# A change to a kernel

A Trainium2 kernel in Tile for eight cores. Each change is traced through the code before it is run; then its result is given, and at the end why.

## The inputs

From the reference program:

~~~python
D_MODEL = 1024
BATCH = 1
SEQ = 512
DEPTH = 1
CONV_WIDTH = D_MODEL // 2
CONV_KERNEL = 31
N_HEADS = 8
HEAD_DIM = 64
ATT_WIDTH = N_HEADS * HEAD_DIM
N_BRANCH = 2
D_FF = -(-8 * D_MODEL // (3 * 256)) * 256
IN_COLS = 2 * CONV_WIDTH + 3 * ATT_WIDTH + N_BRANCH * D_MODEL
Q_BLOCK = 128
EPS = 1e-6
FOX_HEADS = 8
FOX_WIDTH = FOX_HEADS * HEAD_DIM
DIFF_HEADS = 4
DIFF_QK_DIM = 64
DIFF_V_DIM = 2 * DIFF_QK_DIM
DIFF_WIDTH = DIFF_HEADS * DIFF_V_DIM
MIX_WIDTH = FOX_WIDTH + DIFF_WIDTH
D_FF_2 = ((8 * D_MODEL + 767) // 768) * 256
BLOCK_Q = 128
NEG_INF = -1e30
SPLIT_SIZES = (
    FOX_WIDTH,
    FOX_WIDTH,
    FOX_WIDTH,
    FOX_HEADS,
    2 * DIFF_HEADS * DIFF_QK_DIM,
    2 * DIFF_HEADS * DIFF_QK_DIM,
    DIFF_WIDTH,
)
IN_WIDTH = sum(SPLIT_SIZES)
_drawn_inputs = setup_float32
def setup_float32(seed=0):
    out = dict(first_inputs(seed))
    for name, value in second_inputs(seed + 1).items():
        if name != "x":
            out[name + "_2"] = value
    return out
def setup_float32(seed=0):
    import zlib
    import numpy as np
    out = dict(_drawn_inputs(seed))
    spreads = {}
    factors = {'pre_mix_g': 4.247,
     'post_mix_g': 4.002,
     'pre_ffn_g': 4.256,
     'post_ffn_g': 5.415,
     'conv_b': 4.513,
     'conv_ln_g': 7.31,
     'conv_ln_b': 7.859,
     'mix_norm_g_2': 4.346,
     'lambda_q1_2': 200.0,
     'lambda_k1_2': 4.554,
     'lambda_q2_2': 84.72,
     'lambda_k2_2': 23.272,
     'diff_norm_g_2': 24.225,
     'ffn_norm_g_2': 5.349,
     'final_norm_g_2': 23.182}
    for name, (base, spread) in spreads.items():
        noise = np.random.default_rng([zlib.crc32(name.encode()), seed]).standard_normal(out[name].shape)
        drawn = base * np.exp(spread * noise) if base else spread * noise
        out[name] = __import__('jax').numpy.asarray(drawn.astype(out[name].dtype))
    for name, factor in factors.items():
        out[name] = (out[name] * factor).astype(out[name].dtype)
    return out
def setup_inputs():
    return {k: jnp.asarray(v).astype(jnp.bfloat16) for k, v in setup_float32(0).items()}
~~~

## The kernel

This version passes the check below.

~~~python
import contextlib
import ml_dtypes
import numpy as np
from concourse import bass, mybir
BF = mybir.dt.bfloat16
H = mybir.dt.float16
F32 = mybir.dt.float32
A = mybir.ActivationFunctionType
OP = mybir.AluOpType
AX = mybir.AxisListType
G = [list(range(8))]
ALL = ("core_a", "core_b", "hbm")
EPS = 1e-6
NEG = -1e30
def input_shard_spec():
    return {
        "ada_w": (None, ALL, None),
        "c": (None, ALL),
        "conv_w": (None, None, ALL),
        "conv_b": (None, ALL),
        "w_ffn_out": (None, ALL, None),
        "b_forget_2": (None, ALL),
        "w_gate_2": (None, None, ALL),
        "w_up_2": (None, None, ALL),
        "w_down_2": (None, ALL, None),
    }
I32 = mybir.dt.int32
ET = mybir.EngineType
def _consts():
    b = ml_dtypes.bfloat16
    i = np.arange(128)
    up = lambda m: m.astype(np.float32)
    ident = np.eye(128, dtype=np.float32)
    ones = np.ones((128, 128), np.float32)
    negtri = -up(i[:, None] >= i[None, :])
    mask_s = np.where(i[:, None] >= i[None, :], NEG, 0.0)
    mask_q = np.where(i[None, :] > i[:, None], NEG, 0.0)
    id2 = 0.5 * up((i[:, None] % 64) == np.arange(64)[None, :])
    tri = up(i[:, None] <= i[None, :])
    cb = np.concatenate([negtri, -ones, mask_s, mask_q, tri, id2], 1).astype(b)
    t = np.arange(512, dtype=np.float64)
    kd = np.zeros((8, 2, 512), np.float16)
    for r in range(8):
        v = t * 2.0 ** (-2.0 * (r // 2 + 1))
        hi = v.astype(np.float16)
        kd[r, 0] = hi
        kd[r, 1] = v - hi.astype(np.float64)
    return ident.astype(b), cb, kd
def kernel(tc, ins, outs):
    nc = tc.nc
    out = outs[0]
    pid = nc.partition_id()
    id_np, cb_np, kd_np = _consts()
    id_d = nc.inline_tensor(id_np, name="c_id")
    cb_d = nc.inline_tensor(cb_np, name="c_cb")
    kd_d = nc.inline_tensor(kd_np, name="c_kd")
    order = {ET.PE, ET.Activation, ET.DVE, ET.Pool, ET.SP}
    with (
        tc.sbuf_pool(name="sb", bufs=1) as sb,
        tc.psum_pool(name="ps", bufs=8) as pp,
        contextlib.ExitStack() as region,
    ):
        region.enter_context(tc.manual_schedule(engines=order))
        V_, S_, P_, T_ = nc.vector, nc.scalar, nc.gpsimd, nc.tensor
        def T(name, shape, dt=BF, tag=None, bufs=1):
            return sb.tile(shape, dt, name=name, tag=tag or name, bufs=bufs)
        def bank(dt=F32):
            return pp.tile([128, 512 if dt == F32 else 1024], dt, tag="b", name="bank")
        def exch(pairs, **kw):
            with tc.collective(replica_groups=G, shared_outs=[o for o, _ in pairs], sems=len(pairs)) as cc:
                inc = [
                    cc.remote_dma_broadcast_einops(o, i, remote_sem=q, **kw) for q, (o, i) in zip(cc.sems, pairs)
                ]
                for q, n, (o, _) in zip(cc.sems, inc, pairs):
                    cc.wait_inc(q, n, acquire=[o])
        def lnexp():
            S_.preload_act_table_set("natural_log_exp_and_others")
        crow = T("crow", [1, 128])
        nc.sync.dma_start(out=crow[:], in_=ins["c"][0:1, :])
        ada = T("ada", [128, 6144], tag="ada")
        S_.dma_start(out=ada[:, 0:2048], in_=ins["ada_w"][0, :, 0:2048])
        ident = T("ident", [128, 128])
        nc.sync.dma_start(out=ident[:], in_=id_d[:, :])
        vecA = T("vecA", [64, 128])
        vecB = T("vecB", [64, 128])
        vo = {}
        def load_vecs(eng, tile, col, items):
            r0 = 0
            for name, rows in items:
                src = ins[name]
                d = tile[r0:r0 + rows, :]
                if name == "final_norm_g_2":
                    v = src[:].rearrange("(r c) -> r c", c=128)
                elif name in ("conv_ln_g", "conv_ln_b"):
                    v = src[0, :].rearrange("(r a p) -> a r p", r=8, a=4)
                    d = d.rearrange("a (r p) -> a r p", r=8)
                else:
                    v = src[0, :].rearrange("(r c) -> r c", c=128)
                eng.dma_start(out=d, in_=v)
                vo[name] = col + r0
                r0 += rows
        P_.memset(vecA[:], 0.0)
        xt = T("xt", [128, 4, 1024], tag="wo")
        xsrc = ins["x"][0].rearrange("(i p) d -> p i d", p=128)
        for i in range(4):
            (nc.sync if i % 2 else S_).dma_start(out=xt[:, i, :], in_=xsrc[:, i, :])
        load_vecs(P_, vecA, 0, [("ada_b", 48), ("pre_mix_g", 8)])
        w1 = T("w1", [128, 8, 320], tag="w1")
        w_in = ins["w_in"][0]
        src = w_in[:, 0:2560].rearrange("(k p) (j c) -> p k j c", p=128, j=5)
        for k in range(8):
            nc.sync.dma_start(
                out=w1[:, k, :].rearrange("p (j c) -> p j c", j=5), in_=src[:, k, :, bass.ds(pid * 64, 64)]
            )
        cwr = T("cwr", [33, 2, 64])
        P_.memset(cwr[:], 0.0)
        P_.memset(vecB[:], 0.0)
        for n, lo, hi in (("conv_w", 0, 31), ("conv_b", 32, 33)):
            src = ins[n][0] if n == "conv_w" else ins[n][0:1, :]
            P_.dma_start(out=cwr[lo:hi, :, :], in_=src.unsqueeze(1).to_broadcast([hi - lo, 2, 64]))
        wg1 = T("wg1", [128, 8, 256])
        cb = T("cb", [128, 704])
        nc.sync.dma_start(out=cb[:], in_=cb_d[:, :])
        for k in range(4):
            nc.sync.dma_start(
                out=wg1[:, 2 * k:2 * k + 2, :],
                in_=w_in[256 * k:256 * k + 256, 2560:4608].rearrange("(k p) c -> p k c", p=128)[
                    :, :, bass.ds(pid * 256, 256)
                ],
            )
        negtri, negones, mask_s, mask_q, tri = [cb[:, 128 * j:128 * j + 128] for j in range(5)]
        id2 = cb[:, 640:704]
        xs_tok = T("xs_tok", [64, 1024])
        nc.sync.dma_start(out=xs_tok[:], in_=ins["x"][0, bass.ds(pid * 64, 64), :])
        for j in range(8):
            lo = 2048 + 512 * j
            nc.sync.dma_start(out=ada[:, lo:lo + 512], in_=ins["ada_w"][0, :, lo:lo + 512])
        def rows(dst, src):
            for h in range(2):
                nc.sync.dma_start(out=dst[:, 512 * h:512 * h + 512], in_=src[:, 512 * h:512 * h + 512])
        wco = T("wco", [128, 4, 1024])
        wao = T("wao", [128, 4, 1024])
        for t, n in ((wco, "w_conv_out"), (wao, "w_att_out")):
            for a in range(4):
                src = ins[n][0].rearrange("(r a p) c -> a r p c", r=8, a=4)[a]
                for h in range(2):
                    z = slice(512 * h, 512 * h + 512)
                    nc.sync.dma_start(out=t[:, a, z], in_=src[:, :, z])
        wo = T("wo", [128, 8, 1024], tag="wo")
        for k in range(8):
            rows(wo[:, k, :], ins["w_o"][0, 128 * k:128 * k + 128, :])
        wf = T("wf", [128, 8, 2, 352])
        fsrc = ins["w_ffn_in"][0].rearrange("(k p) (j c) -> p k j c", p=128, j=2)
        for k in range(8):
            nc.sync.dma_start(out=wf[:, k, :, :], in_=fsrc[:, k, :, bass.ds(pid * 352, 352)])
        wd = T("wd", [128, 3, 1024], tag="wd")
        for m, q in enumerate((128, 128, 96)):
            rows(wd[0:q, m, :], ins["w_ffn_out"][0, 128 * m:128 * m + q, :])
        w2 = T("w2", [128, 8, 449], tag="w1")
        w_in2 = ins["w_in_2"][0].rearrange("(k p) c -> p k c", p=128)
        fj = w_in2[:, :, 0:1536].rearrange("p k (j c) -> p k j c", j=3)
        dj = w_in2[:, :, 1544:2568].rearrange("p k (j c) -> p k j c", j=2)
        for k in range(8):
            nc.sync.dma_start(
                out=w2[:, k, 0:192].rearrange("p (j c) -> p j c", j=3), in_=fj[:, k, :, bass.ds(pid * 64, 64)]
            )
            nc.sync.dma_start(
                out=w2[:, k, 193:321].rearrange("p (j c) -> p j c", j=2), in_=dj[:, k, :, bass.ds(pid * 64, 64)]
            )
        nc.sync.dma_start(out=w2[:, :, 192:193], in_=w_in2[:, :, 1536:1544][:, :, bass.ds(pid, 1)])
        nc.sync.dma_start(
            out=w2[:, :, 321:449], in_=w_in2[:, :, 2568:3080][:, :, bass.ds((pid // 2) * 128, 128)]
        )
        wo2 = T("wo2", [128, 8, 1024])
        for a in range(4):
            src = ins["w_out_2"][0, 0:512, :].rearrange("(r a p) c -> a r p c", r=8, a=4)[a]
            for h in range(2):
                z = slice(512 * h, 512 * h + 512)
                nc.sync.dma_start(out=wo2[:, a, z], in_=src[:, :, z])
        for a in range(4):
            rows(wo2[:, 4 + a, :], ins["w_out_2"][0, 512 + 128 * a:640 + 128 * a, :])
        wf2 = T("wf2", [128, 8, 2, 352], tag="ada")
        for k in range(8):
            for j, n in enumerate(("w_gate_2", "w_up_2")):
                nc.sync.dma_start(out=wf2[:, k, j, :], in_=ins[n][0, 128 * k:128 * k + 128, :])
        wd2 = T("wd2", [128, 3, 1024], tag="wd")
        for m, q in enumerate((128, 128, 96)):
            rows(wd2[0:q, m, :], ins["w_down_2"][0, 128 * m:128 * m + q, :])
        o1024 = T("o1024", [128, 128])
        o512 = T("o512", [128, 128])
        o128 = T("o128", [128, 128])
        ones = T("ones", [128, 128])
        zer = T("zer", [128, 512])
        V_.memset(zer[:], 0.0)
        V_.memset(ones[:], 1.0)
        epst = T("epst", [128, 1], F32)
        def warm(n):
            p = bank()
            for _ in range(n):
                T_.matmul(p[:], lhsT=zer[:, 0:128], rhs=zer[:], start=True, stop=True)
        warm(5)
        V_.memset(epst[:], EPS)
        V_.memset(o1024[:], 1.0 / 1024)
        V_.memset(o512[:], 1.0 / 512)
        V_.memset(o128[:], 1.0 / 128)
        lnexp()
        def rsqrt(dst, src, scale=1.0, bias=None):
            p = dst.shape[0]
            tmp = T("lnt", [128, 256], F32)
            t = tmp[0:p, 0:dst.shape[1]]
            S_.activation(out=t, in_=src, func=A.Ln, scale=scale, bias=epst[0:p, :] if bias is None else bias)
            S_.activation(out=dst, in_=t, func=A.Exp, scale=-0.5)
        U = T("U", [128, 560], H)
        P_.memset(U[:], 0.0)
        idh = T("idh", [128, 128], H)
        vT = T("vT", [128, 128], F32)
        pc_ = bank()
        T_.matmul(pc_[:, 0:1], lhsT=crow[:], rhs=ones[0:1, 0:1], start=True, stop=True)
        def V(name, n):
            return vT[:, vo[name]:vo[name] + n]
        ce = T("ce", [128, 2], F32)
        cact = T("cact", [128, 2])
        V_.tensor_scalar(out=ce[:, 0:1], in0=pc_[:, 0:1], scalar1=-1.0, scalar2=80.0, op0=OP.mult, op1=OP.min)
        S_.activation(out=ce[:, 0:1], in_=ce[:, 0:1], func=A.Exp)
        V_.tensor_scalar(out=ce[:, 0:1], in0=ce[:, 0:1], scalar1=1.0, scalar2=None, op0=OP.add)
        V_.reciprocal(ce[:, 0:1], ce[:, 0:1])
        V_.tensor_tensor(out=ce[:, 1:2], in0=ce[:, 0:1], in1=pc_[:, 0:1], op=OP.mult)
        V_.tensor_copy(cact[:, 0:1], ce[:, 1:2])
        V_.tensor_tensor(out=cact[:, 1:2], in0=ce[:, 1:2], in1=cact[:, 0:1], op=OP.subtract)
        V_.tensor_copy(idh[:], ident[:])
        modp = T("modp", [128, 48], F32)
        modr = [T("modr0", [128, 8, 16], F32), T("modr1", [128, 8, 32], F32)]
        mod = T("mod", [128, 48], F32)
        def ada_mm(n, lo, hi):
            p = bank()
            for m in range(lo, hi):
                T_.matmul(p[:, 2 * m:2 * m + 2], lhsT=ada[:, m * 128:(m + 1) * 128], rhs=cact[:], start=True, stop=True)
            V_.tensor_reduce(
                out=modp[:, lo:hi], in_=p[:, 2 * lo:2 * hi].rearrange("p (f t) -> p f t", t=2), axis=AX.X, op=OP.add
            )
            exch([(modr[n][:], modp[:, lo:hi])], repeat="R p f -> S p R f")
        def ada_fin(n, lo, hi):
            V_.tensor_reduce(
                out=mod[:, lo:hi], in_=modr[n][:].rearrange("p r f -> p f r"), axis=AX.X, op=OP.add
            )
            V_.tensor_tensor(out=mod[:, lo:hi], in0=mod[:, lo:hi], in1=V("ada_b", 48)[:, lo:hi], op=OP.add)
        ada_mm(0, 0, 16)
        sh1, sc1, ga1, sh2, sc2, ga2 = [mod[:, 8 * j:8 * j + 8] for j in range(6)]
        ss = T("ss", [128, 4, 2], F32)
        st = T("st", [128, 4], F32)
        rs = T("rs", [128, 4], F32)
        junk = T("junk", [128, 1024], tag="snd", bufs=4)
        dg = [T("dg%d" % i, [128, 128], H) for i in range(4)]
        warm_b = bank(BF)
        pcw = bank(BF)
        T_.transpose(pcw[:, 0:33], cwr[:].rearrange("p a b -> p (a b)"), ident[0:33, 0:33])
        warm(4)
        px = [bank() for _ in range(8)]
        def x_stat(i):
            S_.activation(out=junk[:, 0:512], in_=xt[:, i, 0:512], func=A.Square, accum_out=ss[:, i, 0:1])
            V_.tensor_tensor_reduce(
                out=junk[:, 512:1024], in0=xt[:, i, 512:1024], in1=xt[:, i, 512:1024], scale=1.0, scalar=0.0,
                op0=OP.mult, op1=OP.add, accum_out=ss[:, i, 1:2],
            )
            V_.tensor_tensor(out=st[:, i:i + 1], in0=ss[:, i, 0:1], in1=ss[:, i, 1:2], op=OP.add)
        def x_fin(i):
            rsqrt(rs[:, i:i + 1], st[:, i:i + 1], scale=1.0 / 1024)
            V_.tensor_scalar(out=dg[i][:], in0=idh[:], scalar1=rs[:, i:i + 1], scalar2=None, op0=OP.mult)
            for ft in range(8):
                T_.matmul(
                    px[ft][:, i * 128:(i + 1) * 128], lhsT=xt[:, i, ft * 128:(ft + 1) * 128], rhs=dg[i][:],
                    start=True, stop=True,
                )
        x_stat(0)
        x_stat(1)
        pv = warm_b
        T_.transpose(pv[:, 0:64], vecA[:], ident[0:64, 0:64])
        V_.tensor_copy(vT[:, 0:64], pv[:, 0:64])
        x_fin(0)
        x_stat(2)
        x_fin(1)
        x_stat(3)
        ada_fin(0, 0, 16)
        x_fin(2)
        x_fin(3)
        g1 = T("g1", [128, 8], F32)
        V_.scalar_tensor_tensor(out=g1[:], in0=sc1, scalar=1.0, in1=V("pre_mix_g", 8), op0=OP.add, op1=OP.mult)
        cwT = T("cwT", [128, 34], F32)
        V_.tensor_copy(cwT[:, 0:33], pcw[:, 0:33])
        wdg = T("wdg", [128, 8, 2, 64])
        P_.memset(wdg[64:128, 7, 1, :], 0.0)
        for h in range(2):
            for g in range(2):
                n = 8 - (h and g)
                P_.tensor_tensor(
                    out=wdg[64 * h:64 * h + 64, 0:n, g, :],
                    in0=id2[64 * h:64 * h + 64, :].unsqueeze(1).to_broadcast([64, n, 64]),
                    in1=cwT[64 * h:64 * h + 64, 16 * g + h:16 * g + h + 2 * n - 1:2].unsqueeze(2).to_broadcast(
                        [64, n, 64]
                    ),
                    op=OP.mult,
                )
        load_vecs(P_, vecB, 64, [
            ("post_mix_g", 8), ("pre_ffn_g", 8), ("post_ffn_g", 8), ("mix_norm_g_2", 8), ("ffn_norm_g_2", 8),
            ("conv_ln_g", 4), ("conv_ln_b", 4), ("diff_norm_g_2", 1), ("final_norm_g_2", 8),
        ])
        S_.preload_act_table_set("exp_and_others")
        hT = T("hT", [128, 8, 512], H, tag="h8", bufs=3)
        for ft in range(8):
            if ft % 2 == 0:
                S_.activation(
                    out=hT[:, ft, :], in_=px[ft][:], func=A.Identity, scale=g1[:, ft:ft + 1], bias=sh1[:, ft:ft + 1]
                )
            else:
                V_.tensor_scalar(
                    out=hT[:, ft, :], in0=px[ft][:], scalar1=g1[:, ft:ft + 1], scalar2=sh1[:, ft:ft + 1],
                    op0=OP.mult, op1=OP.add,
                )
        pu, pqk = bank(), bank()
        for k in range(8):
            for p, lo in ((pu, 0), (pqk, 128)):
                T_.matmul(p[:], lhsT=w1[:, k, lo:lo + 128], rhs=hT[:, k, :], start=(k == 0), stop=(k == 7))
        qT = T("qT", [64, 512], H)
        kT = T("kT", [64, 512], H)
        sg = T("sg", [64, 512], H)
        S_.activation(out=qT[:], in_=pqk[0:64, :], func=A.Copy, scale=0.125)
        V_.tensor_copy(kT[:], pqk[64:128, :])
        S_.activation(out=sg[:], in_=pu[64:128, :], func=A.Tanh, scale=0.5)
        S_.preload_act_table(A.Softplus)
        V_.scalar_tensor_tensor(out=U[0:64, 30:542], in0=sg[:], scalar=1.0, in1=pu[0:64, :], op0=OP.add, op1=OP.mult)
        V_.tensor_copy(U[64:128, 29:541], U[0:64, 30:542])
        pvv = bank()
        for j in range(4):
            for k in range(8):
                T_.matmul(
                    pvv[:, j * 64:(j + 1) * 64], lhsT=hT[:, k, j * 128:(j + 1) * 128], rhs=w1[:, k, 256:320],
                    start=(k == 0), stop=(k == 7),
                )
        zb = [None] * 4
        sp = [T("sp%d" % j, [128, 512], tag="sp", bufs=8) for j in range(4)]
        at = [T("at%d" % j, [128, 512], H, tag="sp", bufs=8) for j in range(4)]
        spl = [T("spl%d" % j, [128, 512], tag="rc", bufs=4) for j in range(4)]
        for j in (3, 2, 1, 0):
            zb[j] = bank()
            c0 = 128 * j
            T_.matmul(zb[j][:, c0:512], lhsT=kT[:, c0:c0 + 128], rhs=qT[:, c0:512], start=True, stop=False)
            T_.matmul(zb[j][:, c0:c0 + 128], lhsT=ident[:], rhs=mask_s, start=False, stop=True)
            sf32 = T("sf%d" % j, [128, 512], F32, tag="snd", bufs=4)
            S_.activation(out=sf32[:, c0:512], in_=zb[j][:, c0:512], func=A.Softplus)
            V_.tensor_copy(sp[j][:, c0:512], sf32[:, c0:512])
            V_.tensor_tensor(out=spl[j][:, c0:512], in0=sf32[:, c0:512], in1=sp[j][:, c0:512], op=OP.subtract)
        S_.preload_act_table_set("exp_and_others")
        pc, pc2 = bank(), pvv
        for m in range(8):
            lw = wdg[:, m, :, :].rearrange("p a b -> p (a b)")
            T_.matmul(pc[:], lhsT=lw, rhs=U[:, 2 * m:2 * m + 512], start=(m == 0), stop=(m == 7))
            T_.matmul(pc2[:, 256:272], lhsT=lw, rhs=U[:, 2 * m + 512:2 * m + 528], start=(m == 0), stop=(m == 7))
        vv = T("vv", [128, 4, 64], H)
        V_.tensor_copy(vv[:].rearrange("p a b -> p (a b)"), pvv[:, 0:256])
        su_ = T("su_", [64, 8, 64], H)
        cvb = T("cvb", [64, 512], F32, tag="snd", bufs=4)
        S_.activation(out=cvb[:, 0:496], in_=pc[64:128, 16:512], func=A.Identity, bias=cwT[64:128, 32:33])
        S_.activation(out=cvb[:, 496:512], in_=pc2[64:128, 256:272], func=A.Identity, bias=cwT[64:128, 32:33])
        V_.tensor_tensor(
            out=su_[:].rearrange("p s t -> p (s t)"), in0=pc[0:64, :], in1=cvb[:], op=OP.add
        )
        ru = T("ru", [128, 4, 64], H)
        exch([(ru[:], su_[:])], rearrange="R (a p) S f -> S (R p) a f", sizes={"a": 4})
        pxs = bank(BF)
        T_.transpose(pxs[:, 512:576], vecB[:], ident[0:64, 0:64])
        for ft in range(8):
            T_.transpose(pxs[:, ft * 64:ft * 64 + 64], xs_tok[:, ft * 128:(ft + 1) * 128], ident[0:64, 0:64])
        V_.tensor_copy(vT[:, 64:128], pxs[:, 512:576])
        hl = T("hl", [128, 8], F32)
        V_.tensor_scalar(out=hl[:, 0:8], in0=vT[:, vo["conv_ln_g"]:vo["conv_ln_g"] + 8], scalar1=0.5, scalar2=None, op0=OP.mult)
        for j in (3, 2, 1, 0):
            for i in range(3, j - 1, -1):
                for l, h in enumerate((spl, sp)):
                    T_.matmul(
                        zb[j][:, 128 * i:512], lhsT=negtri if i == j else negones, rhs=h[i][:, 128 * i:512],
                        start=False, stop=(i == j and l == 1), skip_group_check=True,
                    )
            S_.activation(out=at[j][:, 128 * j:512], in_=zb[j][:, 128 * j:512], func=A.Exp)
        sgate = T("sgate", [128, 8, 2, 64], H)
        rgate = T("rgate", [128, 8, 2, 64], H)
        def gate_mm(p, j, ks):
            for k in ks:
                T_.matmul(
                    p[:], lhsT=wg1[:, k, j * 128:(j + 1) * 128], rhs=hT[:, k, :], start=(k == 0), stop=(k == 7)
                )
        def gate_out(p, j):
            S_.activation(out=sgate[:, :, j, :], in_=p[:].rearrange("p (s t) -> p s t", s=8), func=A.Tanh, scale=0.5)
        def mean_of(p, src, w, nk):
            for k in range(nk):
                T_.matmul(p, lhsT=w[:], rhs=src[:, k, :], start=(k == 0), stop=(k == nk - 1))
        pg0, pg1 = bank(), bank()
        gate_mm(pg0, 0, range(4))
        po = bank()
        for j in range(4):
            T_.matmul(
                po[0:64, 128 * j:512], lhsT=vv[:, j, :], rhs=at[j][:, 128 * j:512], start=(j == 0), stop=(j == 3)
            )
        so = T("so", [64, 8, 64], H)
        V_.tensor_copy(so[:].rearrange("p s t -> p (s t)"), po[0:64, :])
        ro = T("ro", [128, 4, 64], H)
        exch([(ro[:], so[:])], rearrange="R (a p) S f -> S (R p) a f", sizes={"a": 4})
        pm = bank()
        mean_of(pm[:, 0:64], ru, o512, 4)
        uc = T("uc", [128, 4, 64], F32)
        V_.tensor_tensor(
            out=uc[:], in0=ru[:], in1=pm[:, 0:64].unsqueeze(1).to_broadcast([128, 4, 64]), op=OP.subtract
        )
        usq = T("usq", [128, 4, 64])
        S_.activation(out=usq[:], in_=uc[:], func=A.Square)
        xs = T("xs", [128, 8, 64], F32)
        S_.activation(out=xs[:].rearrange("p a b -> p (a b)"), in_=pxs[:, 0:512], func=A.Copy)
        gate_mm(pg0, 0, range(4, 8))
        pm2 = bank()
        mean_of(pm2[:, 0:64], usq, o512, 4)
        gate_out(pg0, 0)
        nx = T("nx", [128, 64], F32)
        ny = T("ny", [128, 64], I32)
        nt = T("nt", [128, 64], F32)
        nyf = ny[:].bitcast(F32)
        V_.tensor_scalar(out=nx[:], in0=pm2[:, 0:64], scalar1=EPS, scalar2=None, op0=OP.add)
        V_.tensor_scalar(
            out=ny[:], in0=nx[:].bitcast(I32), scalar1=-0.5, scalar2=1597463007.0, op0=OP.mult, op1=OP.add
        )
        for _ in range(2):
            V_.tensor_tensor(out=nt[:], in0=nyf, in1=nyf, op=OP.mult)
            V_.scalar_tensor_tensor(out=nt[:], in0=nt[:], scalar=-0.5, in1=nx[:], op0=OP.mult, op1=OP.mult)
            V_.scalar_tensor_tensor(out=nyf, in0=nt[:], scalar=1.5, in1=nyf, op0=OP.add, op1=OP.mult)
        V_.tensor_tensor(out=uc[:], in0=uc[:], in1=nyf.unsqueeze(1).to_broadcast([128, 4, 64]), op=OP.mult)
        gate_mm(pg1, 1, range(8))
        gate_out(pg1, 1)
        exch(
            [(rgate[:].rearrange("p s j t -> p s (j t)"), sgate[:].rearrange("p s j t -> p s (j t)"))],
            rearrange="R P S F -> S P R F",
        )
        wh = T("wh", [128, 4, 64], F32)
        th = T("th", [128, 4, 64], F32)
        us = T("us", [128, 4, 64], H)
        for a in range(4):
            V_.tensor_scalar(
                out=wh[:, a, :], in0=uc[:, a, :], scalar1=hl[:, a:a + 1], scalar2=hl[:, 4 + a:5 + a],
                op0=OP.mult, op1=OP.add,
            )
            S_.activation(
                out=th[:, a, :], in_=uc[:, a, :], func=A.Tanh, scale=hl[:, a:a + 1], bias=hl[:, 4 + a:5 + a]
            )
        lnexp()
        V_.scalar_tensor_tensor(out=us[:], in0=th[:], scalar=1.0, in1=wh[:], op0=OP.add, op1=OP.mult)
        def shard_mm(p, w, src, nk):
            for m in range(8):
                for k in range(nk):
                    T_.matmul(
                        p[:, m * 64:(m + 1) * 64], lhsT=w[:, k, m * 128:(m + 1) * 128], rhs=src(k),
                        start=(k == 0), stop=(k == nk - 1),
                    )
        pcv, pa = bank(), bank()
        shard_mm(pa, wao, lambda k: ro[:, k, :], 4)
        ada_mm(1, 16, 48)
        shard_mm(pcv, wco, lambda k: us[:, k, :], 4)
        m1 = T("m1", [128, 8, 64], F32, tag="snd", bufs=4)
        m2 = T("m2", [128, 8, 64], F32, tag="snd", bufs=4)
        mg = T("mg", [128, 8, 64], H)
        v3 = lambda p: p[:].rearrange("p (m t) -> p m t", m=8)
        V_.scalar_tensor_tensor(
            out=m1[:].rearrange("p m t -> p (m t)"), in0=rgate[:, 4:8].rearrange("p r j t -> p (r j t)"), scalar=1.0,
            in1=pa[:], op0=OP.add, op1=OP.mult,
        )
        V_.scalar_tensor_tensor(
            out=m2[:].rearrange("p m t -> p (m t)"), in0=rgate[:, 0:4].rearrange("p r j t -> p (r j t)"), scalar=1.0,
            in1=pcv[:], op0=OP.add, op1=OP.mult,
        )
        V_.tensor_tensor(out=mg[:], in0=m1[:], in1=m2[:], op=OP.add)
        py = bank()
        shard_mm(py, wo, lambda k: mg[:, k, :], 8)
        ada_fin(1, 16, 48)
        gg1 = T("gg1", [128, 8], F32)
        V_.scalar_tensor_tensor(out=gg1[:], in0=ga1, scalar=0.5, in1=V("post_mix_g", 8), op0=OP.mult, op1=OP.mult)
        gg2 = T("gg2", [128, 8], F32)
        V_.tensor_tensor(out=gg2[:], in0=ga2, in1=V("post_ffn_g", 8), op=OP.mult)
        g2 = T("g2", [128, 8], F32)
        V_.scalar_tensor_tensor(out=g2[:], in0=sc2, scalar=1.0, in1=V("pre_ffn_g", 8), op0=OP.add, op1=OP.mult)
        sh2h = T("sh2h", [128, 8], H)
        V_.tensor_copy(sh2h[:], sh2)
        cnt = [0]
        def rstd_of(src, half=1.0, w0=7):
            cnt[0] += 1
            n = cnt[0]
            sq = T("sq%d" % n, [128, 8, 64], tag="sq", bufs=2)
            S_.activation(out=sq[:], in_=src, func=A.Square, scale=half)
            p = bank()
            warm(2)
            mean_of(p[:, 0:64], sq, o1024, 8)
            warm(w0)
            r = T("rr%d" % n, [128, 64], H, tag="rr", bufs=2)
            rsqrt(r[:], p[:, 0:64])
            return r[:].unsqueeze(1).to_broadcast([128, 8, 64])
        def bc(v):
            return v.unsqueeze(2).to_broadcast([128, 8, 64])
        def residual(p, gg, xin, name, half=1.0):
            y3 = v3(p)
            xo = T(name, [128, 8, 64], F32, tag="xres", bufs=4)
            if gg is None:
                V_.tensor_tensor(out=xo[:], in0=y3, in1=xin[:], op=OP.add)
                return xo
            yg = T(name + "g", [128, 8, 64], H, tag="yg")
            r = rstd_of(y3, half)
            V_.tensor_tensor(out=yg[:], in0=y3, in1=bc(gg), op=OP.mult)
            V_.tensor_tensor(out=yg[:], in0=yg[:], in1=r, op=OP.mult)
            V_.tensor_tensor(out=xo[:], in0=yg[:], in1=xin[:], op=OP.add)
            return xo
        def norm_gather(xin, g, name, w0=9):
            cuts = ((0, 2), (2, 4), (4, 8))
            hs = [T(name + "h%d" % q, [128, hi - lo, 64], H, tag="hsh%d" % q, bufs=2) for q, (lo, hi) in enumerate(cuts)]
            ha = T(name, [128, 8, 512], H, tag="h8", bufs=3)
            xg = T(name + "x", [128, 8, 64], H, tag="yg")
            r = rstd_of(xin[:], 1.0, w0)
            V_.tensor_tensor(out=xg[:], in0=xin[:], in1=bc(g), op=OP.mult)
            for q, (lo, hi) in enumerate(cuts):
                V_.tensor_tensor(out=hs[q][:], in0=xg[:, lo:hi, :], in1=r[:, lo:hi, :], op=OP.mult)
            exch([(ha[:, lo:hi, :], hs[q][:]) for q, (lo, hi) in enumerate(cuts)], repeat="R p k t -> S p k (R t)")
            return ha
        MS = (128, 128, 96)
        def ffn(ha, wi, wdn, name, sh=None):
            if sh is not None:
                pb = bank()
                for m in range(3):
                    for j in range(2):
                        c = 2 * m + j
                        for k in range(8):
                            T_.matmul(
                                pb[0:MS[m], c:c + 1], lhsT=wi[:, k, j, 128 * m:128 * m + MS[m]], rhs=sh[:, k:k + 1],
                                start=(k == 0), stop=(k == 7),
                            )
                bt = T(name + "bt", [128, 6], F32)
                V_.tensor_copy(bt[:, 0:4], pb[:, 0:4])
                V_.tensor_copy(bt[0:96, 4:6], pb[0:96, 4:6])
                warm(3)
            pg = [bank() for _ in range(6)]
            def up(m, j, k):
                T_.matmul(
                    pg[2 * m + j][0:MS[m], :], lhsT=wi[:, k, j, 128 * m:128 * m + MS[m]], rhs=ha[:, k, :],
                    start=(k == 0), stop=(k == 7),
                )
            for k in range(4):
                for m in range(3):
                    for j in range(2):
                        up(m, j, k)
            S_.preload_act_table(A.Silu)
            z = [T(name + "z%d" % m, [128, 512], H, tag="z%d" % m) for m in range(3)]
            for m in range(3):
                q = MS[m]
                for j in range(2):
                    for k in range(4, 8):
                        up(m, j, k)
                zs = T(name + "zs%d" % m, [128, 512], H, tag="zs", bufs=2)
                if sh is None:
                    S_.activation(out=zs[0:q, :], in_=pg[2 * m][0:q, :], func=A.Silu)
                    V_.tensor_tensor(out=z[m][0:q, :], in0=pg[2 * m + 1][0:q, :], in1=zs[0:q, :], op=OP.mult)
                else:
                    S_.activation(out=zs[0:q, :], in_=pg[2 * m][0:q, :], func=A.Silu, bias=bt[0:q, 2 * m:2 * m + 1])
                    V_.scalar_tensor_tensor(
                        out=z[m][0:q, :], in0=pg[2 * m + 1][0:q, :], scalar=bt[0:q, 2 * m + 1:2 * m + 2],
                        in1=zs[0:q, :], op0=OP.add, op1=OP.mult,
                    )
            lnexp()
            cuts = ((0, 2), (2, 4), (4, 6), (6, 7), (7, 8))
            snd = [
                T(name + "snd%d" % q, [128, 8, hi - lo, 64], H, tag="snd" if q < 4 else "snd4", bufs=4 if q < 4 else 1)
                for q, (lo, hi) in enumerate(cuts)
            ]
            rcv = [
                T(name + "rcv%d" % q, [128, 8, 64 * (hi - lo)], H, tag="rc" if q < 4 else "rc4", bufs=4 if q < 4 else 1)
                for q, (lo, hi) in enumerate(cuts)
            ]
            def down(p, ft, m):
                q = MS[m]
                T_.matmul(
                    p[:], lhsT=wdn[0:q, m, 128 * ft:128 * ft + 128], rhs=z[m][0:q, :], start=(m == 0), stop=(m == 2)
                )
            pd = [bank(), bank()]
            for m in range(3):
                for h in range(2):
                    down(pd[h], h, m)
            for ft in range(2, 8):
                pd.append(bank())
                for m in range(3):
                    down(pd[ft], ft, m)
            for ft in range(8):
                c, (lo, _) = [(c, z_) for c, z_ in enumerate(cuts) if z_[0] <= ft < z_[1]][0]
                if ft % 2 == 0:
                    S_.activation(out=snd[c][:, :, ft - lo, :], in_=v3(pd[ft]), func=A.Copy)
                else:
                    V_.tensor_copy(snd[c][:, :, ft - lo, :], v3(pd[ft]))
            exch(
                [(rcv[c][:], snd[c][:].rearrange("p s f t -> p s (f t)")) for c in range(5)],
                rearrange="R P S F -> S P R F",
            )
            p = bank()
            for c, (lo, hi) in enumerate(cuts):
                for r in range(8):
                    T_.matmul(
                        p[:, 64 * lo:64 * hi], lhsT=ident[:], rhs=rcv[c][:, r, :], start=(r == 0), stop=(r == 7)
                    )
            return p
        x1 = residual(py, gg1[:], xs, "x1", 0.5)
        h2a = norm_gather(x1, g2[:], "h2a", 5)
        lamv = T("lamv", [1, 4, 64])
        for j, n in enumerate(("lambda_q1_2", "lambda_k1_2", "lambda_q2_2", "lambda_k2_2")):
            P_.dma_start(out=lamv[:, j, :], in_=ins[n][0:1, :])
        bfr = T("bfr", [128, 1])
        P_.dma_start(out=bfr[:], in_=ins["b_forget_2"][0:1, 0:1].to_broadcast([128, 1]))
        kaf = T("kaf", [67, 512], H)
        qaf = T("qaf", [67, 512], H)
        kad = T("kad", [66, 512], H)
        qad = T("qad", [66, 512], H)
        P_.dma_start(out=kad[64:66, :], in_=kd_d[bass.ds(pid, 1), :, :].rearrange("o a b -> (o a) b"))
        P_.memset(qaf[64:67, :], 1.0)
        P_.memset(qad[64:66, :], 1.0)
        cf = T("cf", [128, 256], F32)
        P_.tensor_copy(cf[:, 0:128], tri)
        P_.memset(cf[:, 128:256], 1.0)
        py = ffn(h2a, wf, wd, "f1", sh2h)
        lp = T("lp", [1, 2, 64], F32)
        V_.tensor_tensor(out=lp[:], in0=lamv[:, 0:4:2, :], in1=lamv[:, 1:4:2, :], op=OP.mult)
        le = T("le", [1, 2], F32)
        V_.tensor_reduce(out=le[:], in_=lp[:], axis=AX.X, op=OP.add)
        S_.activation(out=le[:], in_=le[:], func=A.Exp)
        lam = T("lam", [1, 2], F32)
        V_.scalar_tensor_tensor(
            out=lam[:, 0:1], in0=le[:, 0:1], scalar=0.2, in1=le[:, 1:2], op0=OP.add, op1=OP.subtract
        )
        lsc = T("lsc", [1, 4], F32)
        V_.tensor_scalar(out=lam[:, 1:2], in0=lam[:, 0:1], scalar1=-1.0, scalar2=None, op0=OP.mult)
        V_.scalar_tensor_tensor(
            out=lsc[:, 0:1], in0=lam[:, 0:1], scalar=1.0, in1=lam[:, 1:2], op0=OP.max, op1=OP.max
        )
        V_.reciprocal(lsc[:, 0:1], lsc[:, 0:1])
        V_.tensor_tensor(out=lsc[:, 1:2], in0=lsc[:, 0:1], in1=lam[:, 0:1], op=OP.mult)
        V_.scalar_tensor_tensor(
            out=lsc[:, 2:3], in0=lsc[:, 0:1], scalar=EPS, in1=lsc[:, 0:1], op0=OP.mult, op1=OP.mult
        )
        nbf = T("nbf", [128, 1], F32)
        V_.tensor_scalar(out=nbf[:], in0=bfr[:], scalar1=-1.0, scalar2=None, op0=OP.mult)
        x2 = residual(py, gg2[:], x1, "x2")
        h3a = norm_gather(x2, V("mix_norm_g_2", 8), "h3a")
        region.close()
        region.enter_context(tc.manual_schedule(engines={ET.Pool, ET.SP}))
        tokw = lambda k, j: h3a[:, k, 128 * j:128 * j + 128]
        pl = bank()
        T_.matmul(pl[:, 0:3], lhsT=cf[0:1, 128:256], rhs=lsc[:, 0:3], start=True, stop=True)
        lsb = T("lsb", [128, 3], F32)
        V_.tensor_copy(lsb[:], pl[:, 0:3])
        dgn = T("dgn", [128, 1], F32)
        V_.tensor_scalar(out=dgn[:], in0=V("diff_norm_g_2", 1), scalar1=0.8, scalar2=None, op0=OP.mult)
        pqd, pqf, pfv = bank(), bank(), bank()
        def qk_mm(p, lo, ks):
            for k in ks:
                T_.matmul(p[:], lhsT=w2[:, k, lo:lo + 128], rhs=h3a[:, k, :], start=(k == 0), stop=(k == 7))
        qk_mm(pqd, 193, range(4))
        qk_mm(pqf, 0, range(4))
        for j in range(4):
            for k in range(8):
                T_.matmul(
                    pfv[:, j * 65:(j + 1) * 65], lhsT=tokw(k, j), rhs=w2[:, k, 128:193], start=(k == 0), stop=(k == 7)
                )
        pf3 = pfv[:, 0:260].rearrange("p (j c) -> p j c", j=4)
        fy = T("fy", [128, 4], F32)
        V_.tensor_scalar(out=fy[:], in0=pf3[:, :, 64], scalar1=-1.0, scalar2=nbf[:, 0:1], op0=OP.mult, op1=OP.add)
        fa = T("fa", [128, 4], F32)
        V_.scalar_tensor_tensor(out=fa[:], in0=fy[:], scalar=-1.0, in1=fy[:], op0=OP.mult, op1=OP.min)
        S_.activation(out=fa[:], in_=fa[:], func=A.Exp)
        S_.activation(out=fa[:], in_=fa[:], func=A.Ln, bias=1.0)
        fs = T("fs", [128, 4], F32)
        V_.scalar_tensor_tensor(out=fs[:], in0=fy[:], scalar=0.0, in1=fa[:], op0=OP.max, op1=OP.add)
        va = T("va", [128, 4, 64], H)
        V_.tensor_copy(va[:], pf3[:, :, 0:64])
        qk_mm(pqd, 193, range(4, 8))
        S_.activation(out=qad[0:64, :], in_=pqd[0:64, :], func=A.Copy, scale=0.125)
        V_.tensor_copy(kad[0:64, :], pqd[64:128, :])
        qk_mm(pqf, 0, range(4, 8))
        S_.activation(out=qaf[0:64, :], in_=pqf[0:64, :], func=A.Copy, scale=0.125)
        V_.tensor_copy(kaf[0:64, :], pqf[64:128, :])
        pcs = bank()
        T_.matmul(pcs[:, 0:4], lhsT=cf[:, 0:128], rhs=fs[:], start=True, stop=False)
        for j in range(1, 4):
            T_.matmul(pcs[:, j:4], lhsT=cf[:, 128:256], rhs=fs[:, 0:4 - j], start=False, stop=(j == 3))
        cs3 = T("cs3", [128, 4, 3], H)
        rem = T("rem", [128, 4], F32)
        V_.tensor_copy(cs3[:, :, 0], pcs[:, 0:4])
        V_.tensor_tensor(out=rem[:], in0=pcs[:, 0:4], in1=cs3[:, :, 0], op=OP.subtract)
        V_.tensor_copy(cs3[:, :, 1], rem[:])
        V_.tensor_tensor(out=cs3[:, :, 2], in0=rem[:], in1=cs3[:, :, 1], op=OP.subtract)
        def scores(i, qa, ka, K, nm, l, e):
            n = 128 * (i + 1)
            p = bank()
            T_.matmul(p[:, 0:n], lhsT=qa[0:K, 128 * i:n], rhs=ka[0:K, 0:n], start=True, stop=False)
            T_.matmul(p[:, 128 * i:n], lhsT=ident[:], rhs=mask_q, start=False, stop=True)
            V_.tensor_reduce(out=nm[:, i:i + 1], in_=p[:, 0:n], axis=AX.X, op=OP.max, negate=True)
            S_.activation(
                out=e[i][:, 0:n], in_=p[:, 0:n], func=A.Exp, bias=nm[:, i:i + 1], accum_out=l[:, i:i + 1]
            )
        def head_tiles(name):
            nm = T(name + "nm", [128, 4], F32)
            l = T(name + "l", [128, 4], F32)
            e = [T(name + "e%d" % i, [128, 512], H, tag="sp", bufs=8) for i in range(4)]
            d = T(name + "d", [128, 4, 128], H)
            return nm, l, e, d
        def transp(i, e, act):
            p = bank(H)
            for j in range(i + 1):
                T_.transpose(p[:, 128 * j:128 * j + 128], e[i][:, 128 * j:128 * j + 128], idh[:])
            t = T("pt", [128, 512], H, tag="rc", bufs=4)
            n = 128 * (i + 1)
            if act:
                S_.activation(out=t[:, 0:n], in_=p[:, 0:n], func=A.Copy)
            else:
                V_.tensor_copy(t[:, 0:n], p[:, 0:n])
            return t
        def inv_l(l, d):
            V_.reciprocal(l[:], l[:])
            P_.tensor_tensor(
                out=d[:], in0=idh[:].unsqueeze(1).to_broadcast([128, 4, 128]),
                in1=l[:].unsqueeze(2).to_broadcast([128, 4, 128]), op=OP.mult,
            )
        def bcast_l(d, name, q):
            p = bank()
            T_.matmul(p[:], lhsT=ones[:], rhs=d[:].rearrange("p a b -> p (a b)"), start=True, stop=True)
            t = T(name + "rl", [128, 512], F32, tag="snd", bufs=4)
            S_.activation(out=t[0:q, :], in_=p[0:q, :], func=A.Copy)
            return t
        def pv_mm(po, w, t, i):
            for j in range(i + 1):
                T_.matmul(
                    po[:, 128 * i:128 * i + 128], lhsT=w(j), rhs=t[:, 128 * j:128 * j + 128],
                    start=(j == 0), stop=(j == i),
                )
        nmd, ld, ed, dd = head_tiles("d")
        nmf, lf, ef, df = head_tiles("f")
        scores(0, qad, kad, 66, nmd, ld, ed)
        scores(1, qad, kad, 66, nmd, ld, ed)
        pr = bank()
        for j in range(4):
            T_.matmul(pr[64:67, 128 * j:128 * j + 128], lhsT=cs3[:, j, :], rhs=idh[:], start=True, stop=True)
        S_.activation(out=kaf[64:67, :], in_=pr[64:67, :], func=A.Copy)
        scores(2, qad, kad, 66, nmd, ld, ed)
        scores(3, qad, kad, 66, nmd, ld, ed)
        pdv = bank()
        def dv_mm(j):
            for k in range(8):
                T_.matmul(
                    pdv[:, j * 128:(j + 1) * 128], lhsT=tokw(k, j), rhs=w2[:, k, 321:449], start=(k == 0), stop=(k == 7)
                )
        dv_mm(0)
        td = [transp(0, ed, True), transp(1, ed, False)]
        scores(0, qaf, kaf, 67, nmf, lf, ef)
        scores(1, qaf, kaf, 67, nmf, lf, ef)
        dv_mm(1)
        dv_mm(2)
        inv_l(ld, dd)
        td.append(transp(2, ed, False))
        scores(2, qaf, kaf, 67, nmf, lf, ef)
        td.append(transp(3, ed, True))
        scores(3, qaf, kaf, 67, nmf, lf, ef)
        dv_mm(3)
        dv = T("dv", [128, 4, 128], H)
        S_.activation(out=dv[:].rearrange("p a b -> p (a b)"), in_=pdv[:], func=A.Copy)
        rld = bcast_l(dd, "d", 128)
        pod = bank()
        for i in range(4):
            pv_mm(pod, lambda j: dv[:, j, :], td[i], i)
        sd = T("sd", [128, 8, 64], H)
        V_.tensor_tensor(out=sd[:].rearrange("p s t -> p (s t)"), in0=pod[:], in1=rld[:], op=OP.mult)
        rd = T("rd", [128, 8, 64], H)
        exch([(rd[:], sd[:])], rearrange="R P S F -> S P R F")
        tf = [transp(0, ef, True), transp(1, ef, False)]
        inv_l(lf, df)
        tf += [transp(2, ef, False), transp(3, ef, True)]
        rlf = bcast_l(df, "f", 64)
        pof = bank()
        for i in range(4):
            pv_mm(pof[0:64], lambda j: va[:, j, :], tf[i], i)
        sf = T("sf", [64, 8, 64], H)
        V_.tensor_tensor(out=sf[:].rearrange("p s t -> p (s t)"), in0=pof[0:64, :], in1=rlf[0:64, :], op=OP.mult)
        rf = T("rf", [128, 4, 64], H)
        exch([(rf[:], sf[:])], rearrange="R (a p) S f -> S (R p) a f", sizes={"a": 4})
        region.close()
        region.enter_context(tc.manual_schedule(engines=order))
        dt_ = T("dt_", [128, 4, 64], F32, tag="th")
        do_ = T("do_", [128, 4, 64], F32, tag="wh")
        V_.tensor_scalar(out=dt_[:], in0=rd[:, 1:8:2, :], scalar1=lsb[:, 1:2], scalar2=None, op0=OP.mult)
        V_.scalar_tensor_tensor(
            out=do_[:], in0=rd[:, 0:8:2, :], scalar=lsb[:, 0:1], in1=dt_[:], op0=OP.mult, op1=OP.subtract
        )
        dsq = T("dsq", [128, 256])
        S_.activation(out=dsq[:], in_=do_[:].rearrange("p a b -> p (a b)"), func=A.Square)
        pds = bank()
        T_.matmul(pds[:, 0:256], lhsT=o128[:], rhs=dsq[:], start=True, stop=True)
        dr = T("dr", [128, 256], F32)
        rsqrt(dr[:], pds[:, 0:256], bias=lsb[:, 2:3])
        dn = T("dn", [128, 4, 64], H)
        V_.scalar_tensor_tensor(
            out=dn[:].rearrange("p a b -> p (a b)"), in0=do_[:].rearrange("p a b -> p (a b)"), scalar=dgn[:, 0:1],
            in1=dr[:], op0=OP.mult, op1=OP.mult,
        )
        pyd, pyf = bank(), bank()
        shard_mm(pyd, wo2[:, 4:8, :], lambda k: dn[:, k, :], 4)
        x3d = residual(pyd, None, x2, "x3d")
        shard_mm(pyf, wo2, lambda k: rf[:, k, :], 4)
        x3 = residual(pyf, None, x3d, "x3")
        h4a = norm_gather(x3, V("ffn_norm_g_2", 8), "h4a")
        py = ffn(h4a, wf2, wd2, "f2")
        x4 = residual(py, None, x3, "x4")
        sq = T("sq9", [128, 8, 64], tag="sq", bufs=2)
        S_.activation(out=sq[:], in_=x4[:], func=A.Square)
        xg = [T("x5g%d" % q, [128, 8, 64], H, tag="yg") for q in range(1)][0]
        V_.tensor_tensor(out=xg[:], in0=x4[:], in1=bc(V("final_norm_g_2", 8)), op=OP.mult)
        prc = bank()
        for h in range(2):
            for k in range(8):
                T_.matmul(
                    prc[64 * h:64 * h + 64, 0:1], lhsT=sq[:, k, :], rhs=o1024[:, 0:1], start=(k == 0), stop=(k == 7)
                )
        rc = T("rc_", [128, 1], F32)
        rsqrt(rc[:], prc[:, 0:1])
        ot = [T("ot%d" % q, [128, 256]) for q in range(2)]
        oa = [T("oa%d" % q, [128, 8, 256], tag="wo" if q else "ada") for q in range(2)]
        pts = [bank(H) for q in range(2)]
        for q in range(2):
            for h in range(2):
                for k in range(2):
                    T_.transpose(pts[q][64 * h:64 * h + 64, 128 * k:128 * k + 128], xg[:, 4 * h + 2 * q + k, :], idh[:])
        V_.tensor_scalar(out=ot[0][:], in0=pts[0][:, 0:256], scalar1=rc[:, 0:1], scalar2=None, op0=OP.mult)
        S_.activation(out=ot[1][:], in_=pts[1][:, 0:256], func=A.Copy, scale=rc[:, 0:1])
        exch([(oa[q][:], ot[q][:]) for q in range(2)], repeat="R p f -> S p R f")
        od = out[0].rearrange("(r t) (h q c) -> h q t r c", t=64, h=2, q=2)
        for q in range(2):
            for h in range(2):
                (S_ if h else nc.sync).dma_start(out=od[h, q], in_=oa[q][64 * h:64 * h + 64, :, :])
~~~

## The check

Each version is built for the chip and then run in the instruction-level simulator with its race detector on. The run must end, and the outputs must be finite and agree with the reference within bounds. A version can fail by a data race, a semaphore race, a deadlock, NaN or inf, wrong values, a read of memory that it has not written, or a refusal by the build. The simulator fills memory that was never written with NaN and refuses most reads of bytes that still belong to an earlier tile. Tile gives a tile its slot at its first write; tiles of one tag take their slots in the order in which the code first writes them, while other ready work may be reordered; a deadlock over slots is found when the kernel is built.

## Change 1, to the kernel above

~~~diff
--- before.py
+++ after.py
@@ -99,12 +99,12 @@
                 eng.dma_start(out=d, in_=v)
                 vo[name] = col + r0
                 r0 += rows
-        P_.memset(vecA[:], 0.0)
+        V_.memset(vecA[:], 0.0)
+        load_vecs(nc.sync, vecA, 0, [("ada_b", 48), ("pre_mix_g", 8)])
         xt = T("xt", [128, 4, 1024], tag="wo")
         xsrc = ins["x"][0].rearrange("(i p) d -> p i d", p=128)
         for i in range(4):
             (nc.sync if i % 2 else S_).dma_start(out=xt[:, i, :], in_=xsrc[:, i, :])
-        load_vecs(P_, vecA, 0, [("ada_b", 48), ("pre_mix_g", 8)])
         w1 = T("w1", [128, 8, 320], tag="w1")
         w_in = ins["w_in"][0]
         src = w_in[:, 0:2560].rearrange("(k p) (j c) -> p k j c", p=128, j=5)
@@ -216,6 +216,7 @@
         vT = T("vT", [128, 128], F32)
         pc_ = bank()
         T_.matmul(pc_[:, 0:1], lhsT=crow[:], rhs=ones[0:1, 0:1], start=True, stop=True)
+        warm(4)
         def V(name, n):
             return vT[:, vo[name]:vo[name] + n]
         ce = T("ce", [128, 2], F32)
@@ -251,11 +252,13 @@
         rs = T("rs", [128, 4], F32)
         junk = T("junk", [128, 1024], tag="snd", bufs=4)
         dg = [T("dg%d" % i, [128, 128], H) for i in range(4)]
-        warm_b = bank(BF)
+        warm(4)
         pcw = bank(BF)
-        T_.transpose(pcw[:, 0:33], cwr[:].rearrange("p a b -> p (a b)"), ident[0:33, 0:33])
-        warm(4)
+        T_.transpose(pcw[:, 64:128], vecA[:], ident[0:64, 0:64])
+        V_.tensor_copy(vT[:, 0:64], pcw[:, 64:128])
         px = [bank() for _ in range(8)]
+        def late_cw():
+            T_.transpose(pcw[:, 0:33], cwr[:].rearrange("p a b -> p (a b)"), ident[0:33, 0:33])
         def x_stat(i):
             S_.activation(out=junk[:, 0:512], in_=xt[:, i, 0:512], func=A.Square, accum_out=ss[:, i, 0:1])
             V_.tensor_tensor_reduce(
@@ -273,9 +276,6 @@
                 )
         x_stat(0)
         x_stat(1)
-        pv = warm_b
-        T_.transpose(pv[:, 0:64], vecA[:], ident[0:64, 0:64])
-        V_.tensor_copy(vT[:, 0:64], pv[:, 0:64])
         x_fin(0)
         x_stat(2)
         x_fin(1)
@@ -286,6 +286,7 @@
         g1 = T("g1", [128, 8], F32)
         V_.scalar_tensor_tensor(out=g1[:], in0=sc1, scalar=1.0, in1=V("pre_mix_g", 8), op0=OP.add, op1=OP.mult)
         cwT = T("cwT", [128, 34], F32)
+        late_cw()
         V_.tensor_copy(cwT[:, 0:33], pcw[:, 0:33])
         wdg = T("wdg", [128, 8, 2, 64])
         P_.memset(wdg[64:128, 7, 1, :], 0.0)
@@ -787,8 +788,6 @@
         V_.tensor_tensor(out=sf[:].rearrange("p s t -> p (s t)"), in0=pof[0:64, :], in1=rlf[0:64, :], op=OP.mult)
         rf = T("rf", [128, 4, 64], H)
         exch([(rf[:], sf[:])], rearrange="R (a p) S f -> S (R p) a f", sizes={"a": 4})
-        region.close()
-        region.enter_context(tc.manual_schedule(engines=order))
         dt_ = T("dt_", [128, 4, 64], F32, tag="th")
         do_ = T("do_", [128, 4, 64], F32, tag="wh")
         V_.tensor_scalar(out=dt_[:], in0=rd[:, 1:8:2, :], scalar1=lsb[:, 1:2], scalar2=None, op0=OP.mult)
@@ -810,6 +809,8 @@
         shard_mm(pyd, wo2[:, 4:8, :], lambda k: dn[:, k, :], 4)
         x3d = residual(pyd, None, x2, "x3d")
         shard_mm(pyf, wo2, lambda k: rf[:, k, :], 4)
+        region.close()
+        region.enter_context(tc.manual_schedule(engines=order))
         x3 = residual(pyf, None, x3d, "x3")
         h4a = norm_gather(x3, V("ffn_norm_g_2", 8), "h4a")
         py = ffn(h4a, wf2, wd2, "f2")
~~~

### Trace

**Step 1: the hunks, in order.**
- Hunk 1: `V_.memset(vecA[:], 0.0)` replaces the Pool memset. `load_vecs` for `ada_b` and `pre_mix_g` moves from Pool to `nc.sync`, ahead of the `xt` loads. Touches `vecA` [64,128].
- Hunk 2: adds `warm(4)` after the `pc_` matmul. One extra tile of PSUM tag `b`.
- Hunk 3: drops `warm_b`, puts `warm(4)` before `pcw`, transposes `vecA` into `pcw[:, 64:128]`, copies that to `vT[:, 0:64]`, and wraps the `cwr` transpose into `pcw[:, 0:33]` in `late_cw`. Tag `b`, `vT`.
- Hunk 4: drops the `pv` transpose and copy after `x_stat(1)`.
- Hunk 5: calls `late_cw()` just before `V_.tensor_copy(cwT[:, 0:33], pcw[:, 0:33])`.
- Hunks 6 and 7: move the return to `manual_schedule(engines=order)` from before `dt_` to after the `pyf` `shard_mm`. Touches the order of `dt_`, `do_`, `dsq`, `pds`, `dr`, `dn`, `pyd`, `x3d`, `pyf`.

**Step 2: `vecA`.** Does every byte have a writer before the transpose reads all 64 rows? The DVE memset covers 64 rows. The DMAs fill 0:48 and 48:56, since `r0` runs 0, 48, 56. Rows 56:64 keep zero. `vo` gives `ada_b` 0 and `pre_mix_g` 48, as before. A DVE memset of SBUF and a plain load through SP are both legal. The memset-to-DMA and DMA-to-PE edges come from tile accesses, which Tile orders with semaphores. SP now waits for one memset that depends on nothing, so nothing circular arises here.

**Step 3: hunk 2.** `warm` takes one bank, runs four matmuls with `start=True, stop=True`, and nothing reads it. Its inputs `zer` are memset before the first `warm(5)`. The tile is released after its fourth matmul. `pc_` is still live then, for the `ce` ops, which makes two banks. There is room.

**Step 4: layout inside `pcw`.** `pcw` is `bank(BF)`, 1024 two-byte elements, 2 KiB. The first transpose writes columns 64 to 127: even count, starting at byte 128. The late one writes columns 0 to 32, 33 elements. The Trainium skill's PSUM page says a 2-byte transpose writes pairs as 4-byte words, and that an odd count zeroes the half-word after the last element; that is column 33. Columns 64 to 127 are not touched, and have been copied to `vT` by then. `cwT` reads only 0:33. The identity slices are [64,64] and [33,33], matching 64 and 33 input partitions. The values are sound.

**Step 5: how many banks are live around `px`?** The pool is `tc.psum_pool(name="ps", bufs=8)`, and every `bank()` has tag `b` and size 2 KiB, so there are 8 slots in all. A tile takes its slot at first write and gives it back after its last accessor.

The live range of `pcw` now: first write is `T_.transpose(pcw[:, 64:128], vecA[:], ...)`, before `x_fin(0)`. Last accessor is `V_.tensor_copy(cwT[:, 0:33], pcw[:, 0:33])`, after `x_fin(3)`, `ada_fin` and `g1`.

The live range of `px[ft]`: first write in `x_fin(0)`, last access in the `hT` loop, which comes after the `wdg` block.

The earlier tiles (`warm` banks, `pc_`, the `ada_mm` bank) have their last accessors ahead of this point and drain without help from later code.

**Step 6: running `x_fin(0)` by hand.** On PE the trips are:
- ft=0: `px[0]` takes a slot; with `pcw`, 2 of 8.
- ft=3: `px[3]`; 5 of 8.
- ft=6: `px[6]`; 8 of 8.
- ft=7: `px[7]` needs a ninth slot. It must be released by `pcw` or by one of `px[0..6]`.

Can one of `px[0..6]` be freed? Each is still to be written in `x_fin(1)`, `x_fin(2)` and `x_fin(3)`, then read for `hT`. Those matmuls follow ft=7 of `x_fin(0)` on PE. So no.

Can `pcw` be freed? Its last reader is the `cwT` copy on DVE. That copy now needs the data of `T_.transpose(pcw[:, 0:33], ...)`, issued by `late_cw()`. That call stands after all four `x_fin` calls, so on PE it is behind `px[7]`.

**Step 7: is the same count of nine present before the change, and how did it clear?** Yes: `pcw` plus eight `px`. There the `cwr` transpose was issued on PE before `px`, so only the DVE copy was outstanding. DVE reaches that copy through `dg`, `x_stat`, `ada_fin` and `g1`, which use `xt`, `rs`, `modr` and `vT`; none reads `px`. The `pv` transpose feeding `vT` was also ahead of `px` on PE. So `px[7]` merely waited, and the copy let it go. The change puts a PE instruction into the release chain of `pcw`, which is what the old order lacked.

**Step 8: might PE pull the late transpose ahead?** This stretch is inside `tc.manual_schedule(engines=order)`, and `order` lists `ET.PE`, `ET.DVE` and the others. Its definition is not printed; the name and the full engine set indicate that those engines keep the code's order, while the later region leaves PE out by design. Under code order the late transpose stays behind the `px` writes. The hardware's reorder window does not help: the TensorE page says it only pulls weight loads ahead, and matmuls remain in program order.

The cycle is therefore: `px[7]` write → slot of `pcw` → `cwT` copy → late transpose → PE order → `px[7]` write.

**Step 9: hunks 6 and 7.** The tail up to `pyf` moves into the region where only Pool and SP are fixed. `dt_` and `do_` reuse the one-slot tags `th` and `wh`, whose earlier users `th` and `wh` ended at `us`. `x3d` is the third tile of tag `xres`, with four slots. With `gg=None`, `residual` takes neither `yg` nor `rr`. `lsb` and `dgn` are written earlier. `rf` and `rd` arrive by `cc.wait_inc` with `acquire`. Data dependences order the chain `do_`, `dsq`, `pds`, `dr`, `dn`, `pyd`. Live banks are `pds`, `pyd` and `pyf`, with `pof` finishing. No fault shows in the printed lines.

**Step 10: weighing.** The `vecA` move, the packed bank and the region shift hold up. The slot cycle of steps 5 to 8 does not depend on timing: nine banks are needed from eight, and the one that could be freed waits on PE work queued behind the request. It is expected to be found as a deadlock when the kernel is built. The remaining doubt is whether the scheduler could reorder PE there, which the unseen `manual_schedule` would have to allow.

Verdict before the run: it deadlocks (chance of passing: 5 in 100).

### Result

The version deadlocked.

~~~text
concourse.bass_interp.DeadlockException: Deadlock detected!
Tile bank_357 (needed by I-375, InstMatmult from kernel.py::273) is waiting for a slot of tag 'b' of pool 'ps' (bufs=8); all of that tag's slots are held by bank_347, bank_350, bank_351, bank_352, bank_353, bank_354, bank_355, bank_356.
Tile wo_174 (needed by I-175, InstDMACopy from kernel.py::140) is waiting for a slot of tag 'wo' (without tag= or offset=, a tile's tag is its name) of pool 'sb' (bufs=1); all of that tag's slots are held by xt_120.
If the tiles on a line above must be live at the same time, raise bufs= for their tag or give some of them another tag.
Core 0, ins I-176, InstDMACopy from kernel.py::140 deadlocked waiting for instruction I-175, InstDMACopy from kernel.py::140 to start in instruction I-176
Core 0, ins I-177, InstDMACopy from kernel.py::140 deadlocked waiting for instruction I-176, InstDMACopy from kernel.py::140 to start in instruction I-177
Core 0, ins I-185, InstDMACopy from kernel.py::140 deadlocked waiting for instruction I-184, InstDMACopy from kernels/tile_own_b
~~~

## Trying a fix

Steps 5 to 8 found it: bank_357 is px[7], bank_350 to bank_356 likely px[0..6], and bank_347 likely pcw. The wo and DMA lines follow; the message is cut. The late transpose needs its own bank, so pcw ends at the vT copy while cwr stays late.

~~~diff
--- before.py
+++ after.py
@@ -259,5 +259,7 @@
         px = [bank() for _ in range(8)]
         def late_cw():
-            T_.transpose(pcw[:, 0:33], cwr[:].rearrange("p a b -> p (a b)"), ident[0:33, 0:33])
+            p = bank(BF)
+            T_.transpose(p[:, 0:33], cwr[:].rearrange("p a b -> p (a b)"), ident[0:33, 0:33])
+            return p
         def x_stat(i):
             S_.activation(out=junk[:, 0:512], in_=xt[:, i, 0:512], func=A.Square, accum_out=ss[:, i, 0:1])
@@ -287,6 +289,6 @@
         V_.scalar_tensor_tensor(out=g1[:], in0=sc1, scalar=1.0, in1=V("pre_mix_g", 8), op0=OP.add, op1=OP.mult)
         cwT = T("cwT", [128, 34], F32)
-        late_cw()
-        V_.tensor_copy(cwT[:, 0:33], pcw[:, 0:33])
+        pcl = late_cw()
+        V_.tensor_copy(cwT[:, 0:33], pcl[:, 0:33])
         wdg = T("wdg", [128, 8, 2, 64])
         P_.memset(wdg[64:128, 7, 1, :], 0.0)
~~~

px[7] now waits only for the vT copy, whose transpose precedes px on PE. The new risk is a ninth bank behind eight px tiles: the late transpose waits for a px slot. ScalarE can free px[0] in the hT loop, because g1 and sh1 come from DVE work before the cwT copy, and no ScalarE work there needs cwT. No cycle remains; a hidden fault in the longer free region is the lesser doubt. Chance of passing: 87 in 100.

The patched version passed the check.

The pass confirms that splitting the tile removes the slot cycle; the patched version was not run on a chip. It cures the fault and keeps the late `cwr` transpose, but that transpose waits until a `px` tile is released, and the `cwT` copy holds DVE's odd `hT` tiles behind it. Moving the `hT` loop ahead of `late_cw()` would put the odd `hT` tiles ahead of that copy, though the transpose would still need a slot that a `px` tile gives back. No run tested the other hunks alone.

## Why change 1 failed

The rule that decides the case is the stated slot behaviour, with `bufs=8` for tag `b`: a tile keeps its slot until its last accessor, so at least one holder's last accessor must not depend on work that an in-order engine holds behind the write wanting the slot. Before the change, the `cwr` transpose stood ahead of `px` on PE, and only a DVE copy that needs no `px` remained.

On a chip. The build stops while the instructions are being ordered, so no program exists and nothing reaches a chip.

The trace in hindsight. Steps 5 to 8 decided it, and they hold. Step 8 rested on the unprinted definition of `manual_schedule`; the deadlock settles that doubt, since PE did not bring the late transpose forward. Step 9 found no fault in the moved region, and the patched version leaves that move unchanged, so the simulator accepts it; the `vecA` load through `nc.sync` and the added `warm(4)` and the one moved ahead of `pcw` are kept there too. The trace named no second fault.

To carry over. When a PSUM tile's later write is moved behind a group of tiles on the same tag, count the live tiles against `bufs`, and check that at least one holder can be released without an instruction queued on the same in-order engine behind the write that needs the slot.
